# A change to a kernel

A Trainium2 kernel in Tile. Each change is traced through the code before it is run; then its result is given, and at the end why.

## The inputs

From the reference program:

~~~python
D_MODEL = 1024
BATCH = 1
SEQ = 256
DEPTH = 2
ATTN_HEADS = 8
ATTN_KV_HEADS = 2
ATTN_HEAD_DIM = D_MODEL // ATTN_HEADS
ATTN_WIDTH = ATTN_HEADS * ATTN_HEAD_DIM
ATTN_KV_WIDTH = ATTN_KV_HEADS * ATTN_HEAD_DIM
ATTN_ROT_DIM = ATTN_HEAD_DIM // 4
IDX_HEADS = 8
IDX_DIM = 64
IDX_ROT_DIM = IDX_DIM // 4
INDEX_TOPK = 256
Q_BLOCK = 128
ROPE_THETA = 500000.0
GDN_HEADS = 8
GDN_DK = 128
GDN_DV = 128
GDN_QK_WIDTH = GDN_HEADS * GDN_DK
GDN_WIDTH = GDN_HEADS * GDN_DV
GDN_QKV_WIDTH = 2 * GDN_QK_WIDTH + GDN_WIDTH
CONV_K = 4
CHUNK = 64
N_BRANCH = 2
NORM_EPS = 1e-6
IN_SPLITS = [
    ATTN_WIDTH,
    ATTN_KV_WIDTH,
    ATTN_KV_WIDTH,
    ATTN_WIDTH,
    IDX_HEADS * IDX_DIM,
    IDX_DIM,
    IDX_HEADS,
    GDN_QKV_WIDTH,
    GDN_WIDTH,
    GDN_HEADS,
    GDN_HEADS,
    N_BRANCH * D_MODEL,
]
IN_COLS = sum(IN_SPLITS)
IN_SPLIT_IDX = [sum(IN_SPLITS[:i + 1]) for i in range(len(IN_SPLITS) - 1)]
N_MIXERS = 4
HEADS_PER_GROUP = 4
NSA_HEADS = HEADS_PER_GROUP
def setup_inputs(seed=0):
    out = dict(first_inputs(seed))
    for name, value in second_inputs(seed + 1).items():
        if name != "x":
            out[name + "_2"] = value
    return out
def setup_inputs(seed=0):
    import zlib
    import numpy as np
    out = dict(_drawn_inputs(seed))
    spreads = {}
    factors = {'gdn_norm_gain': 2.714,
     'nsa_qk_gain_2': 4.113,
     'diff_qk_gain_2': 3.167,
     'gla_norm_2': 3.37,
     'hgrn_norm_2': 3.337,
     'ple_norm_2': 38.636,
     'diff_lambda_2': 4.219,
     'diff_norm_2': 5.619,
     'norm_ffn_2': 3.002}
    for name, (base, spread) in spreads.items():
        noise = np.random.default_rng([zlib.crc32(name.encode()), seed]).standard_normal(out[name].shape)
        drawn = base * np.exp(spread * noise) if base else spread * noise
        out[name] = __import__('jax').numpy.asarray(drawn.astype(out[name].dtype))
    for name, factor in factors.items():
        out[name] = (out[name] * factor).astype(out[name].dtype)
    return out
~~~

## The kernel

This version passes the check below. Parts that the changes do not touch are left out, as marked.

~~~python
import itertools
import math
from contextlib import ExitStack
import numpy as np
import concourse.bass as bass
import concourse.tile as tile
from concourse import mybir
F32 = mybir.dt.float32
F32R = mybir.dt.float32r
BF = mybir.dt.bfloat16
I32 = mybir.dt.int32
U32 = mybir.dt.uint32
# ... lines 13 to 16 left out
T, D, P = 256, 1024, 128
# ... lines 18 to 21 left out
def _consts():
# ... lines 23 to 30 left out
    groups = [
        [("ident", (k == m)), lv[8], lv[16], lv[32], lv[64], ("ntri", np.where(m <= k, 0.0, NEG))],
# ... lines 33 to 41 left out
        at = 0
# ... lines 43 to 62 left out
def interleave(*gens):
    gens = list(gens)
    while gens:
        for g in list(gens):
            if next(g, gens) is gens:
                gens.remove(g)
# ... lines 69 to 74 left out
def load_w(k, srcs, ncol, kb=KD, name="raw"):
    raw = raw_tile(k, [P, kb, ncol], name)
    c = 0
    for src in srcs if isinstance(srcs, (list, tuple)) else [srcs]:
        n = src.shape[1]
        k.nc.sync.dma_start(raw[:, :, c : c + n], src.rearrange("(k p) c -> p k c", p=P))
        c += n
    return raw
def split(k, raw_view, shape, room=None):
    nc = k.nc
    if room:
        hi, lo = (room(shape) for _ in range(2))
    else:
        hi = k.wspl.tile(shape, F32R, tag="wh", name="whi")
        lo = k.wspl.tile(shape, F32R, tag="wl", name="wlo")
    nc.scalar.copy(hi, raw_view)
    k.nsplit += 1
    eng = nc.gpsimd if (k.gp_every and k.nsplit % k.gp_every == 0) else nc.vector
    k.last_split = eng.tensor_sub(lo, raw_view, hi)
    return hi, lo
# ... lines 95 to 98 left out
def chunks(k, src, ncol, nk=KD, kload=4, ksub=2, room=None, nroom=4):
    for k0 in range(0, nk, kload):
        rows = slice(k0 * P, (k0 + kload) * P)
        raw = load_w(k, [q[rows] for q in src] if isinstance(src, list) else src[rows], ncol, kload)
        for k1 in range(0, kload, ksub):
            if room and (k0 + k1) // ksub < nroom:
                with k.tc.issue_after(k.last_act.ins), k.tc.issue_after(k.last_dve.ins):
                    w = zip(*[split(k, raw[:, k1 + j, :], [P, ncol], room) for j in range(ksub)])
            else:
                w = [[t[:, j, :] for j in range(ksub)]
                     for t in split(k, raw[:, k1 : k1 + ksub, :], [P, ksub, ncol])]
            yield k0 + k1, list(w)
def ahead(k, src, ncol, n=2):
    g = chunks(k, src, ncol)
    return itertools.chain([next(g) for _ in range(n)], g)
def proj_tok(k, src, ncol, hl, evac, kload=4, ksub=2, pre=None, lag=1, room=None, nroom=4):
    nc = k.nc
    hi, lo = hl
    nk = hi.shape[1]
    ps = [k.pmm.tile([P, 512], F32, tag="mm", name=f"pt{tt}")[:, :ncol] for tt in range(2)]
    def go(tt, k0, w):
        sl = slice(tt * P, (tt + 1) * P)
        for j in range(ksub):
            kk = k0 + j
            k.last_mm = mm3(nc, ps[tt], hi[:, kk, sl], lo[:, kk, sl], w[0][j], w[1][j], kk == 0, kk == nk - 1)
    late = []
    for c in pre or chunks(k, src, ncol, nk, kload, ksub, room, nroom):
        go(0, *c)
        late.append(c)
        if len(late) > lag:
            go(1, *late.pop(0))
    evac(0, ps[0])
    for c in late:
        go(1, *c)
    evac(1, ps[1])
def mm_ch(nc, o, wh, wl, hi, lo, sl=slice(0, T)):
    for kk in range(KD):
        r = mm3(nc, o[:, sl], wh[:, kk, :], wl[:, kk, :], hi[:, kk, sl], lo[:, kk, sl], kk == 0, kk == KD - 1)
    return r
def proj_ch_steps(k, src, ncol, hl, evac, lw=256):
    nc = k.nc
    hi, lo = hl
    for l0 in range(0, ncol, lw):
        n = min(lw, ncol - l0)
        raw = load_w(k, src[:, l0 : l0 + n], n)
        ps = k.pmm.tile([P, 512], F32, tag="mm", name="pc")
        done = []
        for c0 in range(0, n, P):
            w = min(P, n - c0)
            wh, wl = split(k, raw[:, :, c0 : c0 + w], [P, KD, w])
            o = ps[:w, 2 * c0 : 2 * c0 + 256]
            mm_ch(nc, o, wh, wl, hi, lo)
            done.append(((l0 + c0) // P, o))
        for b, o in done:
            evac(b, o)
        yield
def proj_ch(k, src, ncol, hl, evac):
    interleave(proj_ch_steps(k, src, ncol, hl, evac))
def powm(k, out, in_, e):
    n = in_.shape[1]
    return k.nc.gpsimd.tensor_tensor(out, in_, k.pw[e][:, :n], op=ALU.pow)
def new_ss(k):
    k.ss = k.nrm.tile([P, 2, 2], F32, tag="ss", name="ss")
def sumsq(k, ss, tt, j, x, junk):
    k.nc.scalar.activation(junk, x, AF.Square, scale=D**-0.5, accum_out=ss[:, tt, j : j + 1])
def rms(k, ss, tt):
    ms = k.nrm.tile([P, 1], F32, tag="ms", name="nms")
    k.nc.vector.scalar_tensor_tensor(ms, ss[:, tt, 0:1], ss[:, tt, 1:2], k.eps, op0=ALU.add, op1=ALU.add)
    r = k.nrm.tile([P, 1], F32, tag="nr", name="nr", bufs=4)
    powm(k, r, ms, -0.5)
    return r
def next_gain(k):
    if k.gains:
        k.gain = k.nrm.tile([P, D], F32, tag="gain", name="gain", bufs=1)
        k.nc.sync.dma_start(k.gain, k.gains.pop(0).partition_broadcast(P))
def tile_T(k, hl, src, tt, qs=(0, 1)):
    nc = k.nc
    hi, lo = hl
    sl = slice(tt * P, (tt + 1) * P)
    for q in qs:
        pool, tag, bufs = ((k.pmm, "mm", None), (k.pmx, "gd", 2))[tt]
        pt = pool.tile([P, 512], F32, tag=tag, bufs=bufs, name="ptr").rearrange("p (a b) -> p a b", a=4)
        for j in range(4):
            kk = 4 * q + j
            nc.tensor.transpose(pt[:, j, :], src[:, kk * P : (kk + 1) * P], k.ident)
        h = hi[:, 4 * q : 4 * q + 4, sl]
        k.last_act = nc.scalar.copy(h, pt)
        k.last_dve = nc.vector.tensor_sub(lo[:, 4 * q : 4 * q + 4, sl], pt, h)
def new_T(k):
    return [k.xt.tile([P, KD, T], F32R, tag="x" + n, name="x" + n) for n in "hl"]
def norm_T(k, xn=None, between=None):
    nc = k.nc
    hl = new_T(k)
    if xn is None:
        xn = k.wraw.tile([P, 2, D], F32, tag="raw", name="xn")
    for tt in range(2):
        r = rms(k, k.ss, tt)
        for h in halves(D):
            nc.vector.scalar_tensor_tensor(xn[:, tt, h], k.x[:, tt, h], r, k.gain[:, h], op0=ALU.mult, op1=ALU.mult)
        with ExitStack() as es:
            if between and tt:
                between()
                es.enter_context(k.tc.issue_after(k.last_mm.ins))
            tile_T(k, hl, xn[:, tt], tt)
    next_gain(k)
    return hl
def final_norm_T(k, ss1, ss3):
    nc = k.nc
    hl = new_T(k)
    xn = k.wraw.tile([P, 2, D], F32, tag="raw", name="xn")
    r1s = []
    for tt in range(2):
        r1 = rms(k, ss1, tt)
        q = k.nrm.tile([P, 1], F32, tag="fq", name="fq")
        nc.vector.tensor_mul(q, r1, r1)
        s3 = k.nrm.tile([P, 1], F32, tag="fs", name="fs")
        nc.vector.tensor_add(s3, ss3[:, tt, 0:1], ss3[:, tt, 1:2])
        nc.vector.scalar_tensor_tensor(s3, s3, q, k.eps, op0=ALU.mult, op1=ALU.add)
        r2 = k.nrm.tile([P, 1], F32, tag="nr", name="nr", bufs=4)
        k.last_pool = powm(k, r2, s3, -0.5)
        nc.vector.tensor_mul(r2, r2, r1)
        for h in halves(D):
            nc.vector.scalar_tensor_tensor(xn[:, tt, h], k.x[:, tt, h], r2, k.gain[:, h], op0=ALU.mult, op1=ALU.mult)
        tile_T(k, hl, xn[:, tt], tt)
        r1s.append(r1)
    with k.tc.issue_after(k.last_pool.ins):
        for tt in range(2):
            nc.gpsimd.tensor_scalar(k.x[:, tt], k.x[:, tt], r1s[tt], 1.0, op0=ALU.mult, op1=ALU.mult)
    next_gain(k)
    return hl
def load_consts(k, a, name, first=0, q=None):
    n = CONSTS[name].shape[1]
    t = k.const.tile([P, n], F32, name=name)
    for s, e in ((0, first), (first, n)):
        if e > s:
            (q or k.nc.sync).dma_start(t[:, s:e], a[name][:, s:e])
    for n, (i, s, e) in _C.items():
        if CNAMES[i] == name:
            k.c[n] = t[:, s:e]
def setup(k, a):
    nc = k.nc
    cp = k.const
    k.c = {}
    k.x = cp.tile([P, 2, D], F32, name="x")
    for tt in range(2):
        for h in halves(D):
            nc.sync.dma_start(k.x[:, tt, h], a["x"][0, tt * P : (tt + 1) * P, h])
    load_consts(k, a, "cst", P)
    k.gains = [a["norm_gain"][0], a["norm_gain"][1], a["norm_attn_2"][0], a["norm_ffn_2"][0], a["ple_norm_2"][0],
               a["norm_attn_2"][1], a["norm_ffn_2"][1], a["ple_norm_2"][1]]
    next_gain(k)
    k.ident = k.c["ident"]
    k.ones = cp.tile([P, 1], F32, name="ones")
    nc.vector.memset(k.ones, 1.0)
    k.eps = cp.tile([P, 1], F32, name="eps")
    nc.vector.memset(k.eps, EPS)
    k.pw = {}
    for e in (-0.5, 0.5):
        k.pw[e] = cp.tile([P, 16], F32, name=f"pw{'m' if e < 0 else 'p'}")
        nc.vector.memset(k.pw[e], e)
    new_ss(k)
    for tt in range(2):
        for j, h in enumerate(halves(D)):
            sumsq(k, k.ss, tt, j, k.x[:, tt, h], k.pmm.tile([P, 512], F32, tag="mm", name="junk"))
    k.pk = [packed(k, a, 0)]
def packed(k, a, l):
    nc = k.nc
    raw = k.nrm.tile([P, P], F32, tag="pkraw", name="pkraw", bufs=1)
    nc.sync.dma_start(raw[0:96], a["conv_w"][l].rearrange("k (b c) -> (k b) c", c=P))
    pt = k.pmm.tile([P, 512], F32, tag="mm", name="pkt")[:, :96]
    nc.tensor.transpose(pt, raw[:96], k.ident[:96, :96])
    pk = k.nrm.tile([P, 96], F32, tag=f"pk{l}", name="pk", bufs=1)
    nc.vector.tensor_copy(pk, pt)
    return pk
def setup_rest(k, a):
    nc = k.nc
    k.identb = k.nrm.tile([P, P], BF, name="identb", bufs=1)
    nc.vector.tensor_copy(k.identb, k.ident)
    k.ntrib = k.nrm.tile([P, P], BF, name="ntrib", bufs=1)
    nc.vector.tensor_copy(k.ntrib, k.c["ntri"])
def bcast(k, name, src, n, q=None):
    t = k.const.tile([P, n], F32, name="bc_" + name)
    (q or k.nc.sync).dma_start(t, src.partition_broadcast(P))
    return t
def rope_setup(k, a):
    nc = k.nc
    cp = k.const
# ... lines 286 to 291 left out
        for tt in range(2):
# ... lines 293 to 338 left out
def block1_layer(k, a, l, hl, pre):
# ... lines 340 to 343 left out
    if True:
# ... lines 345 to 352 left out
        def ev_qi(tt, ps):
# ... lines 354 to 357 left out
            for m in range(4):
                nc.tensor.transpose(pt[:, m * P : (m + 1) * P], qi[:, m * P : (m + 1) * P], k.ident)
# ... lines 360 to 363 left out
        def ev_ki(tt, ps):
# ... lines 365 to 375 left out
            nc.tensor.transpose(pt[:, :P], ki.rearrange("p a d -> p (a d)"), k.ident)
            nc.scalar.copy(kiT[:, tt * P : (tt + 1) * P], pt[:, :P])
        def ev_kic(b, ps):
# ... lines 379 to 381 left out
            for tt in range(2):
                nc.tensor.transpose(pt[:, tt, :72], kt[:, tt * P : (tt + 1) * P], k.ident[:72, :72])
# ... lines 384 to 420 left out
        k.gp_every = 4
        interleave(conv_steps(4168, ev_qk("k", kc)))
# ... lines 423 to 437 left out
        for tt in range(2):
            nc.tensor.transpose(ba[:, tt, :], bs[:, tt * P : (tt + 1) * P], k.ident[:16, :16])
# ... lines 440 to 466 left out
        gp = pst("gp")[:, :24]
        nc.tensor.matmul(gp[:, 0:16], c["triu"], g.rearrange("p t h -> p (t h)"), start=True, stop=True)
        nc.tensor.matmul(gp[:, 16:24], c["sl"], g[:, 0, :], start=True, stop=True)
        gc = one.tile([P, 24], F32, name="gc")
        nc.vector.tensor_copy(gc, gp)
# ... lines 472 to 489 left out
        def inverse(tt, U):
# ... lines 491 to 504 left out
            for u in U:
                kkp = v4(gdt("kk"))
                u.at = un.tile(bc, F32, tag="at", name="at")
# ... lines 508 to 541 left out
            for s in (8, 16):
# ... lines 543 to 551 left out
                for u in U:
                    xp = v4(gdt("xp"))
                    for h in range(4):
                        nc.tensor.transpose(xp[:, h, :], u.Y[:, h, :], k.ident)
# ... lines 556 to 571 left out
            for s in (32, 64):
                prs = [(slice(b, b + s), slice(b + s, b + 2 * s)) for b in range(0, P, 2 * s)]
                yield
                for u in U:
                    xp = v4(gdt("xp"))
                    u.X = un.tile([P, 4, 64], F32, tag="X", name="X")
                    for ev_, _ in prs:
                        for h in range(4):
                            nc.tensor.matmul(xp[ev_, h, :s], u.Y[ev_, h, ev_], k.ident[ev_, ev_], start=True, stop=True)
# ... lines 581 to 655 left out
        interleave(inverse(0, U[0]))
        def ev_v(cb, ps):
# ... lines 658 to 660 left out
            for tt in range(2):
                nc.tensor.transpose(pt[:, tt * P : (tt + 1) * P], th[:, tt * P : (tt + 1) * P], k.ident)
# ... lines 663 to 696 left out
        k.gp_every = 0
        for hg in range(2):
            pt = pst("kt")
            for h in range(4):
                nc.tensor.transpose(pt[:, h * P : (h + 1) * P], kc[:, hg * 4 + h, 0:P], k.ident)
# ... lines 702 to 707 left out
        interleave(outputs(0, U[0]), inverse(1, U[1]))
        interleave(outputs(1, U[1]))
        keep = []
        for tt in range(2):
# ... lines 712 to 743 left out
        def ev_qa(hg):
            def ev(tt, ps):
# ... lines 746 to 749 left out
                for m in range(4):
                    nc.tensor.transpose(pt[:, m * P : (m + 1) * P], qt[:, m * P : (m + 1) * P], k.ident)
# ... lines 752 to 754 left out
        def ev_kv(tt, ps):
# ... lines 756 to 760 left out
            for m in range(2):
                nc.tensor.transpose(pt[:, m * P : (m + 1) * P], qt[:, m * P : (m + 1) * P], k.ident)
# ... lines 763 to 768 left out
        def at_a(tt, hp):
            S = P * (tt + 1)
            lp = pst("lg").rearrange("p (h s) -> p h s", h=2)
# ... lines 772 to 786 left out
        def at_b(r, tt, hp):
            pr, su = r
            pt = pst("prt").rearrange("p (h s t) -> p h s t", h=2, s=2)
            for j in range(2):
                for st in range(tt + 1):
                    nc.tensor.transpose(pt[:, j, st, :], pr[:, j, st * P : (st + 1) * P], k.ident)
# ... lines 793 to 818 left out
        k.after = k.last_split
# ... lines 820 to 823 left out
        def room(shape):
            pool, tag = next(left)
# ... lines 826 to 862 left out
        if l == 0:
            pre = qi_ahead(k, a, 1)
            hl = norm_T(k)
# ... lines 866 to 881 left out
def open_pools(k, es, raw_bufs=4, spl_bufs=3):
    tc = k.tc
    k.const = es.enter_context(tc.tile_pool(name="const", bufs=1))
    k.pmm = es.enter_context(tc.tile_pool(name="pmm", bufs=3, space=PSUM))
    k.pmx = es.enter_context(tc.tile_pool(name="pmx", bufs=2, space=PSUM))
    k.wraw = es.enter_context(tc.tile_pool(name="wraw", bufs=raw_bufs))
    k.wspl = es.enter_context(tc.tile_pool(name="wspl", bufs=spl_bufs))
    k.xt = es.enter_context(tc.tile_pool(name="xt", bufs=1))
    k.nrm = es.enter_context(tc.tile_pool(name="nrm", bufs=2))
# ... lines 891 to 893 left out
    k.gp_every = 0
O_NSA, O_DIFF, O_GLA, O_HG = 0, 256, 512, 768
LEVELS = (1, 2, 4, 8, 16, 32, 64)
def setup_b2(k, a, es):
# ... lines 898 to 909 left out
        r.on = cp.tile([P, 3, 64], F32, name=f"on{l}")
# ... lines 911 to 914 left out
    with k.tc.issue_after(k.last_pool.ins):
# ... lines 916 to 922 left out
def prepare_b2(k):
    nc = k.nc
    cp = k.const
    pt = k.pmm.tile([P, 512], F32, tag="mm", name="pct")[:, :70]
    nc.tensor.transpose(pt, k.pcraw[:70], k.ident[:70, :70])
# ... lines 928 to 966 left out
def block2_mixers(k, a, l, hl, pre):
# ... lines 968 to 971 left out
    k.gp_every = 4
    with ExitStack() as es:
# ... lines 974 to 985 left out
        def ev_dqk(tt, ps):
# ... lines 987 to 1000 left out
            for m in range(4):
                nc.tensor.transpose(pt[:, m * P : (m + 1) * P], dqk[:, 4 * m : 4 * m + 4].rearrange("p g d -> p (g d)"),
                                    k.ident)
            nc.scalar.copy(dT[:, :, tt * P : (tt + 1) * P], pt.rearrange("p (m t) -> p m t", m=4))
        proj_tok(k, None, 512, hl, ev_dqk, pre=pre)
        if l == 0:
            with tc.issue_after(k.last_dve.ins):
# ... lines 1008 to 1020 left out
        for tt in range(2):
# ... lines 1022 to 1033 left out
        for tt in range(2):
            gain = lambda i: r2.nsa[:, 64 * i : 64 * i + 64]
            qn = n2("qn").rearrange("p (g d) -> p g d", d=64)
            for g in range(6):
                src = [0, 64, 128, 192, 384, 512][g]
                dst = qn[:, g if g < 5 else 6]
                nc.vector.scalar_tensor_tensor(dst, nsa[:, tt, src : src + 64], nr[:, tt, g : g + 1],
# ... lines 1041 to 1044 left out
            for m in range(4):
                nc.tensor.transpose(pt[:, m * P : (m + 1) * P], qn[:, 2 * m : 2 * m + 2].rearrange("p g d -> p (g d)"),
                                    k.ident)
# ... lines 1048 to 1055 left out
        def compressed():
            zp = gdt("zp").rearrange("p (j n) -> p j n", j=4)[:, :2]
            selm = k.ident.rearrange("p (n two) -> p n two", two=2)
# ... lines 1059 to 1080 left out
            for j in range(2):
# ... lines 1082 to 1090 left out
                for b in range(2):
                    nc.tensor.transpose(ht[:, b, :15], th[:, b * P : (b + 1) * P], k.ident[:15, :15])
# ... lines 1093 to 1117 left out
            nc.tensor.transpose(kct[:, :16], kcs[:16].rearrange("p a d -> p (a d)"), k.ident[:16, :16])
# ... lines 1119 to 1149 left out
            for tt in range(2):
                nc.tensor.transpose(pt[:64, tt * P : (tt + 1) * P], pc_[:, tt].rearrange("p h n -> p (h n)"), k.ident)
# ... lines 1152 to 1170 left out
        def transposed(pr, tt, name):
            pt = pst(name).rearrange("p (n s t) -> p n s t", n=2, s=2)
            for n in range(2):
                for st in range(tt + 1):
                    nc.tensor.transpose(pt[:, n, st, :], pr[:, n, st * P : (st + 1) * P], k.ident)
# ... lines 1176 to 1254 left out
        next(comp)
# ... lines 1256 to 1292 left out
        pt = k.pmm.tile([P, 512], F32, tag="mm", name="glt")
        for tt in range(2):
            nc.tensor.transpose(pt[:16, tt * P : (tt + 1) * P], glt[:, tt, :], k.ident)
# ... lines 1296 to 1299 left out
        gp = k.pmm.tile([P, 512], F32, tag="mm", name="gp")[:, :T]
        nc.tensor.matmul(gp, wg2, glr, start=True, stop=True)
        y = w2("gy")[:, :T]
        nc.vector.tensor_scalar(y, gp, k.pc[:, PC_GB + l : PC_GB + l + 1], None, op0=ALU.add)
# ... lines 1304 to 1329 left out
        for tt in range(2):
# ... lines 1331 to 1337 left out
        for tt in range(2):
            nc.gpsimd.tensor_tensor(k.AT[:, tt], k.ident[:, None].to_broadcast([P, 8, P]),
# ... lines 1340 to 1351 left out
            nc.vector.tensor_tensor(Ev[:, :, 0, :], bv[:, :, 0, s - 1 : s].to_broadcast([P, npair, s]),
                                    bv[:, :, 0, :], op=ALU.subtract)
            if s == 64:
                nc.scalar.activation(Ev[:, :, 0, :], Ev[:, :, 0, :], AF.Exp)
            else:
                nc.scalar.activation(E, E, AF.Exp)
            Kt = sm.tile([P, 3, T], F32, tag="Kt", name="Kt")
            nc.gpsimd.tensor_tensor(Kt, kcat, E, op=ALU.mult)
            od = lambda ap: ap.rearrange("p (b two s) -> p b two s", two=2, s=s)[:, :, 1, :]
            Qg = sm.tile([P, 4, P], F32, tag="Qg", name="Qg")
            Qh = sm.tile([P, 2, 2, P], F32, tag="Qh", name="Qh")
            bs = lambda ap: ap.rearrange("p (b s) -> p b s", s=s)
            od4 = lambda ap: ap.rearrange("p h (b two s) -> p h b two s", two=2, s=s)[:, :, :, 1, :]
            bs4 = lambda ap: ap.rearrange("p h (b s) -> p h b s", s=s)
            bc4 = lambda ap, n: ap[:, None].to_broadcast([P, n, P // s, s])
            nc.vector.tensor_tensor(bs4(Qg), od4(k.qbg), bc4(od(E[:, 0, :]), 4), op=ALU.mult)
            for cb in range(2):
                nc.gpsimd.tensor_tensor(bs4(Qh[:, cb]), od4(k.qbh[:, cb]), bc4(od(E[:, 1 + cb, :]), 2),
                                        op=ALU.mult)
            pg = gdt("pg").rearrange("p (t h i) -> p t h i", t=2, h=4)
            ph = gdt("ph").rearrange("p (t h i) -> p t h i", t=2, h=4)
            for tt in range(2):
                sl = slice(tt * P, (tt + 1) * P)
                hs = slice(tt * 64, (tt + 1) * 64)
                nc.tensor.matmul(pg[:, tt], Kt[:, 0, sl], Qg[:, :, hs], start=True, stop=True)
                for cb in range(2):
                    nc.tensor.matmul(ph[:, tt, 2 * cb : 2 * cb + 2], Kt[:, 1 + cb, sl], Qh[:, cb, :, hs],
                                     start=True, stop=True)
            for o, ps in ((0, pg), (4, ph)):
                if s >= 32:
                    for b in range(0, P, 2 * s):
                        nc.scalar.copy(k.AT[b : b + s, :, o : o + 4, b + s : b + 2 * s],
                                       ps[b : b + s, :, :, b // 2 : b // 2 + s])
                    continue
                for tt in range(2):
                    nc.vector.copy_predicated(od4(k.AT[:, tt, o : o + 4, :]),
                                              bs(k.lvm[s])[:, None].to_broadcast([P, 4, 64 // s, s]),
                                              bs4(ps[:, tt]))
        E = sm.tile([P, 3, T], F32, tag="E", name="Ex")
        b4 = b_.rearrange("p a (n s) -> p a n s", n=4)
        E4 = E.rearrange("p a (n s) -> p a n s", n=4)
        last = lambda n: b4[:, :, n, 63:64].to_broadcast([P, 3, 64])
        nc.vector.tensor_tensor(E4[:, :, 1, :], last(1), b4[:, :, 1, :], op=ALU.subtract)
        nc.vector.tensor_tensor(E4[:, :, 0, :], last(0), b4[:, :, 0, :], op=ALU.subtract)
        nc.vector.tensor_tensor(E4[:, :, 0, :], E4[:, :, 0, :], last(1), op=ALU.add)
        nc.vector.tensor_copy(E4[:, :, 2, :], b4[:, :, 2, :])
        nc.vector.tensor_tensor(E4[:, :, 3, :], b4[:, :, 3, :], last(2), op=ALU.add)
        nc.scalar.activation(E, E, AF.Exp)
        Kt = sm.tile([P, 3, T], F32, tag="Kt", name="Ktx")
        nc.gpsimd.tensor_tensor(Kt[:, :, :P], kcat[:, :, :P], E[:, :, :P], op=ALU.mult)
        Qg = sm.tile([P, 4, P], F32, tag="Qg", name="Qgx")
        Qh = sm.tile([P, 2, 2, P], F32, tag="Qh", name="Qhx")
        nc.vector.tensor_tensor(Qg, k.qbg[:, :, P:], E[:, 0:1, P:].to_broadcast([P, 4, P]), op=ALU.mult)
        for cb in range(2):
            nc.gpsimd.tensor_tensor(Qh[:, cb], k.qbh[:, cb, :, P:], E[:, 1 + cb : 2 + cb, P:].to_broadcast([P, 2, P]),
                                    op=ALU.mult)
        pg = gdt("pgx").rearrange("p (h i) -> p h i", h=4)
        ph = gdt("phx").rearrange("p (h i) -> p h i", h=4)
        nc.tensor.matmul(pg, Kt[:, 0, :P], Qg, start=True, stop=True)
        for cb in range(2):
            nc.tensor.matmul(ph[:, 2 * cb : 2 * cb + 2], Kt[:, 1 + cb, :P], Qh[:, cb], start=True, stop=True)
        nc.scalar.copy(AX_[:, 0:4, :], pg)
        nc.scalar.copy(AX_[:, 4:8, :], ph)
        last, tc.cur_priority = tc.cur_priority, first
        def map_a(kind, tt, m):
            return (nsa_a, diff_a)[kind](kind, tt, m)
        def map_b(r, kind, tt, m):
            return (nsa_b, diff_b)[kind](r, kind, tt, m)
        staggered([(kind, tt, m) for tt in range(2) for m in range(2) for kind in (1, 0)], [map_a, map_b])
        tc.cur_priority = last
        def silu2(out, ps, n):
            th = w2("sth")[:, :n]
            nc.scalar.activation(th, ps, AF.Tanh, scale=0.5)
            nc.vector.scalar_tensor_tensor(out, th, 1.0, ps, op0=ALU.add, op1=ALU.mult)
        def ev_rio(tt, ps):
            nc.scalar.copy(vv[:, tt, 1, :], ps[:, :256])
            silu2(og[:, tt, 1, :], ps[:, 256:], 256)
        proj_tok(k, w[:, 1948:2204], 256, hl, lambda tt, ps: silu2(og[:, tt, 0, :], ps, 256), kload=8, ksub=4)
        proj_tok(k, w[:, 2716:3228], 512, hl, ev_rio)
        k.gp_every = 0
# ... lines 1432 to 1437 stand in the diff
                v = lambda st: vv[:, st, h // 4, 64 * (h % 4) : 64 * (h % 4) + 64]
                if tt == 1:
                    nc.tensor.matmul(po[:, h, :], AX_[:, h, :], v(0), start=True, stop=False)
                nc.tensor.matmul(po[:, h, :], k.AT[:, tt, h, :], v(tt), start=tt == 0, stop=True)
            mv = mix[:, tt, O_GLA:].rearrange("p (h d) -> p h d", d=64)
            sq = sm.tile([P, 8, 64], F32, tag="E", name="msq")
            nc.scalar.activation(sq, po, AF.Square)
            for j in range(2):
                o4 = og[:, tt, j].rearrange("p (h d) -> p h d", h=4)
                nc.gpsimd.tensor_tensor(o4, o4, r2.on[:, 1 + j : 2 + j, :].to_broadcast([P, 4, 64]), op=ALU.mult)
            ss = sm.tile([P, 8], F32, tag="mss", name="mss")
            nc.vector.tensor_reduce(ss, sq, axis=AX.X, op=ALU.add)
            nc.vector.tensor_scalar(ss, ss, 4.0 / 64, 4 * EPS, op0=ALU.mult, op1=ALU.add)
            powm(k, ss, ss, -0.5)
            nc.vector.tensor_tensor(mv, po, og[:, tt].rearrange("p j (h d) -> p (j h) d", d=64), op=ALU.mult)
            nc.vector.tensor_tensor(mv, mv, ss[:, :, None].to_broadcast([P, 8, 64]), op=ALU.mult)
            tile_T(k, ml, mix[:, tt], tt)
        new_ss(k)
        def ev_o(j):
            def ev(tt, ps):
                o = k.x[:, tt, j * 512 : (j + 1) * 512]
                nc.vector.tensor_add(o, o, ps)
# ... lines 1460 to 1467 stand in the diff
        def room(shape):
            t = next(left, None)
            if t is None:
                k.nleft += 1
                tag, bufs = (("n2", 6), ("w2", 3))[k.nleft % 4 == 0]
                t = sm.tile(shape, F32R, tag=tag, name="left", bufs=bufs)
            return t
        k.nleft = 0
        proj_tok(k, wo[:, 512:], 512, ml, ev_o(1), lag=4, room=room)
        if l == 0:
            level_tiles(k)
        return setup
F = 3584
def ple_setup(k, a, l):
    nc = k.nc
    pr = raw_tile(k, [P, 2, 256], "ple_p")
    nc.sync.dma_start(pr, a["p_2"][l, 0].rearrange("(t p) d -> p t d", p=P))
    raw = load_w(k, a["ple_w_proj_2"][l], D, 2)
    ph = k.wspl.tile([P, 2, T], F32R, tag="wh", name="ple_h")
    pl = k.wspl.tile([P, 2, T], F32R, tag="wl", name="ple_l")
    pt = k.pmm.tile([P, 512], F32, tag="mm", name="plet").rearrange("p (a b) -> p a b", a=2)
    for j in range(2):
        for tt in range(2):
# ... lines 1491 to 1497 stand in the diff
        yield
        proj_tok(k, None, 512, (ph, pl), ev(h), pre=[(0, w)])
def ple_ahead(k, a, l):
    return ahead(k, a["ple_w_gate_2"][l][:, :512], 512)
def ple(k, a, l, sm, pre, room=None):
    nc = k.nc
    wg = a["ple_w_gate_2"][l]
    hl = norm_T(k)
    if l == 0:
        new_ss(k)
    def ev(j):
        def f(tt, ps):
            th = sm.tile([P, 512], F32, tag="h", name="pth")
            nc.scalar.activation(th, ps, AF.Tanh, scale=0.5)
            sl = slice(j * 512, (j + 1) * 512)
            nc.vector.scalar_tensor_tensor(th, th, 1.0, k.pp[:, tt, sl], op0=ALU.add, op1=ALU.mult)
            o = k.x[:, tt, sl]
            nc.vector.tensor_add(o, o, th)
            if l == 0:
                sumsq(k, k.ss, tt, j, o, ps)
            else:
                nc.sync.dma_start(a["out"][0, tt * P : (tt + 1) * P, sl], o)
        return f
    proj_tok(k, None, 512, hl, ev(0), pre=pre)
    proj_tok(k, wg[:, 512:], 512, hl, ev(1), lag=1 if room is None else 4, room=room)
def ffn_dense(k, a, l, setup):
    nc, tc = k.nc, k.tc
    with tc.tile_pool(name="ff", bufs=2) as sm, tc.tile_pool(name="ff1", bufs=1) as one:
        k.pp = one.tile([P, 2, D], F32, name="ple_pp")
        wg, wu, wd = a["ffn_w_gate_2"][0], a["ffn_w_up_2"][0], a["ffn_w_down_2"][0]
        def room(shape):
            return sm.tile(shape, F32R, tag="room", name="wr", bufs=16)
        def down(tt, fb, hh, hl_, ds):
            ts = slice(tt * P, (tt + 1) * P)
            for j in range(2):
                k.last_mm = mm3(nc, acc[tt][j], hh[:, ts], hl_[:, ts], *ds[j], fb == 0, fb == F // P - 1)
        NF = F // P
        prev = []
        for f0 in range(0, F, 256):
            rg = load_w(k, wg[:, f0 : f0 + 256], 256)
            ru = load_w(k, wu[:, f0 : f0 + 256], 256)
            if f0 == 0:
                pre = [split(k, r[:, :, :P], [P, KD, P]) for r in (rg, ru)]
                hi, lo = norm_T(k, between=lambda: interleave(setup))
                acc = [[k.pmx.tile([P, 512], F32, tag=("mx", "gd")[tt], bufs=(3, 2)[tt], name=f"fa{tt}{j}")
                        for j in range(2)] for tt in range(2)]
            rd = load_w(k, wd[f0 : f0 + 256, :], D, 2)
            for b in range(2):
                cs = slice(b * P, (b + 1) * P)
                gu = k.pmm.tile([P, 512], F32, tag="mm", name="gu")
                for i, r in enumerate((rg, ru)):
                    ws = split(k, r[:, :, cs], [P, KD, P]) if f0 or b else pre[i]
                    mm_ch(nc, gu[:, i * T : (i + 1) * T], *ws, hi, lo)
                th = sm.tile([P, T], F32, tag="fth", name="fth", bufs=3)
                nc.scalar.activation(th, gu[:, :T], AF.Tanh, scale=0.5)
                nc.vector.scalar_tensor_tensor(th, th, 1.0, gu[:, :T], op0=ALU.add, op1=ALU.mult)
                nc.vector.scalar_tensor_tensor(th, th, 0.5, gu[:, T:], op0=ALU.mult, op1=ALU.mult)
                hh = sm.tile([P, T], F32R, tag="fh", name="hh", bufs=3)
                hl_ = sm.tile([P, T], F32R, tag="fl", name="hl", bufs=3)
                nc.scalar.copy(hh, th)
                nc.gpsimd.tensor_sub(hl_, th, hh)
                fb = f0 // P + b
                prev.append((fb, hh, hl_, rd[:, b, :]))
                if 0 < fb < NF - 2 or fb == NF - 1:
                    pb, ph, pl, dw = prev.pop(0)
                    dh, dl = split(k, dw, [P, D])
                    for tt in range(2):
                        down(tt, pb, ph, pl, [(dh[:, h], dl[:, h]) for h in halves(D)])
        new_ss(k)
        last = [(fb, hh, hl_, [split(k, dw[:, h], [P, 512], room) for h in halves(D)]) for fb, hh, hl_, dw in prev]
        for tt in range(2):
            with tc.issue_after(k.last_mm.ins):
                for q in last:
                    down(tt, *q)
            for j in range(2):
                o = k.x[:, tt, j * 512 : (j + 1) * 512]
                nc.vector.tensor_add(o, o, acc[tt][j])
                sumsq(k, k.ss, tt, j, o, acc[tt][j])
        ple(k, a, l, sm, ple_ahead(k, a, l), room)
        pre = dqk_ahead(k, a, 1)
        return norm_T(k), pre
def moe(k, a, l, setup):
    nc, tc = k.nc, k.tc
    c = k.c
    with (
        tc.tile_pool(name="mo", bufs=2) as sm,
        tc.tile_pool(name="mo1", bufs=1) as one,
        tc.tile_pool(name="wraw2", bufs=7) as k.wraw2,
    ):
        k.raws = [(k.wraw, "raw")] * 4 + [(k.wraw2, "raw")] * 7
        k.const = one
        ch = one.tile([P, 2, D], F32R, tag="xh", name="ch")
        cl = one.tile([P, 2, D], F32R, tag="xl", name="cl")
        load_consts(k, a, "cst3")
        k.pp = one.tile([P, 2, D], F32, name="ple_pp")
        xn = k.wraw.tile([P, 2, D], F32, tag="raw", name="xn")
        rw = k.nrm.tile([P, KD, 12], F32, tag="pk0", name="rw", bufs=1)[:, :, :8]
        nc.scalar.dma_start(rw, a["moe_router_2"][0].rearrange("(k p) c -> p k c", p=P))
        rs = k.nrm.tile([P, 2, KD, 8], F32R, tag="pkraw", name="rs", bufs=1)
        rh, rl = rs[:, 0], rs[:, 1]
        nc.scalar.copy(rh, rw)
        nc.vector.tensor_sub(rl, rw, rh)
        hi, lo = norm_T(k, xn, lambda: next(setup))
        mxt = lambda name: k.pmx.tile([P, 512], F32, tag="mx", bufs=3, name=name)
        io8 = c["iota"][:, :8]
        onesm = one.tile([P, P], F32, name="onesm")
        nc.vector.memset(onesm, 1.0)
        lt = mxt("lt")[:8, :T]
        k.last_mm = mm_ch(nc, lt, rh, rl, hi, lo)
        lts = sm.tile([8, T], F32, tag="owT", name="lts")
        nc.scalar.copy(lts, lt)
        lg = mxt("lg")[:, :16].rearrange("p (t e) -> p t e", t=2)
        for tt in range(2):
            k.last_mm = nc.tensor.transpose(lg[:, tt], lts[:, tt * P : (tt + 1) * P], k.ident[:8, :8])
        with tc.issue_after(k.last_mm.ins):
            interleave(setup)
        m8 = one.tile([P, 2, 8], F32, name="m8")
        i8 = one.tile([P, 2, 8], U32, name="i8")
        i8f = one.tile([P, 2, 8], F32, name="i8f")
        s1 = one.tile([P, 2, 8], F32, name="sel1")
        s2 = one.tile([P, 2, 8], F32, name="sel2")
        sel = one.tile([P, 2, 8], F32, name="sel")
        for tt in range(2):
            nc.vector.max(m8[:, tt], lg[:, tt])
            nc.vector.max_index(i8[:, tt], m8[:, tt], lg[:, tt])
            nc.vector.tensor_copy(i8f[:, tt], i8[:, tt])
            nc.vector.tensor_scalar(s1[:, tt], io8, i8f[:, tt, 0:1], None, op0=ALU.is_equal)
            nc.vector.tensor_scalar(s2[:, tt], io8, i8f[:, tt, 1:2], None, op0=ALU.is_equal)
            nc.vector.tensor_add(sel[:, tt], s1[:, tt], s2[:, tt])
        pp_ = mxt("pos")[:, :16]
        nc.tensor.matmul(pp_, c["su"], sel.rearrange("p t e -> p (t e)"), start=True, stop=False)
        nc.tensor.matmul(pp_[:, 8:16], onesm, sel[:, 0], start=False, stop=True)
        pos = one.tile([P, 2, 8], F32, name="pos")
        nc.vector.tensor_copy(pos, pp_.rearrange("p (t e) -> p t e", t=2))
        k.raws += [(k.xt, "xh"), (k.xt, "xl")]
        k.xt = one
        wt = one.tile([P, 2, 2], F32, name="wt")
        cmb = one.tile([P, 2, 8], F32, name="cmb")
        nc.vector.tensor_tensor(wt[:, :, 1], m8[:, :, 1], m8[:, :, 0], op=ALU.subtract)
        nc.scalar.activation(wt[:, :, 1], wt[:, :, 1], AF.Exp)
        nc.vector.tensor_scalar(wt[:, :, 0], wt[:, :, 1], 1.0, None, op0=ALU.add)
        nc.vector.reciprocal(wt[:, :, 0], wt[:, :, 0])
        nc.vector.tensor_mul(wt[:, :, 1], wt[:, :, 1], wt[:, :, 0])
        for tt in range(2):
            nc.vector.tensor_scalar(cmb[:, tt], s1[:, tt], wt[:, tt, 0:1], None, op0=ALU.mult)
            nc.vector.scalar_tensor_tensor(cmb[:, tt], s2[:, tt], wt[:, tt, 1:2], cmb[:, tt],
                                           op0=ALU.mult, op1=ALU.add)
        for tt in range(2):
            nc.scalar.copy(ch[:, tt], xn[:, tt])
            nc.gpsimd.tensor_sub(cl[:, tt], xn[:, tt], ch[:, tt])
        ptot = mxt("ptot")[:1, :8]
        for tt in range(2):
            nc.tensor.matmul(ptot, k.ones, sel[:, tt], start=tt == 0, stop=tt == 1)
        cnt = one.tile([1, 1], F32, name="cnt")
        cnti = one.tile([1, 1], I32, name="cnti")
        nc.vector.tensor_reduce(cnt, ptot, axis=AX.X, op=ALU.max)
        nc.vector.tensor_copy(cnti, cnt)
        wg, wu, wd = a["moe_w_gate_2"][0], a["moe_w_up_2"][0], a["moe_w_down_2"][0]
        def gather(e, base):
            oh = sm.tile([P, 2, P], F32R, tag="oh", name="oh", bufs=1)
            ow = sm.tile([P, 2, P], F32, tag="ow", name="ow", bufs=1)
            io = c["iota"][:, base : base + P]
            for tt in range(2):
                nc.vector.tensor_scalar(oh[:, tt], io, pos[:, tt, e : e + 1], sel[:, tt, e : e + 1],
                                        op0=ALU.is_equal, op1=ALU.mult)
                nc.vector.tensor_scalar(ow[:, tt], io, pos[:, tt, e : e + 1], cmb[:, tt, e : e + 1],
                                        op0=ALU.is_equal, op1=ALU.mult)
            xg = [sm.tile([P, KD, P], F32R, tag=f"xg{i}", name=f"xg{i}") for i in range(2)]
            for i, src in enumerate((ch, cl)):
                for q in range(2):
                    ps = k.pmx.tile([P, 512], F32, tag="mx", bufs=3, name="gat").rearrange("p (b s) -> p b s", b=4)
                    for b in range(4):
                        kk = 4 * q + b
                        for tt in range(2):
                            nc.tensor.matmul(ps[:, b], src[:, tt, kk * P : (kk + 1) * P], oh[:, tt],
                                             start=tt == 0, stop=tt == 1)
                    (nc.scalar.copy if i else nc.vector.tensor_copy)(xg[i][:, 4 * q : 4 * q + 4], ps)
            pt = k.pmx.tile([P, 512], F32, tag="mx", bufs=3, name="owt")[:, :T]
            for tt in range(2):
                nc.tensor.transpose(pt[:, tt * P : (tt + 1) * P], ow[:, tt], k.ident)
            owT = sm.tile([P, T], F32, tag="owT", name="owT")
            nc.scalar.copy(owT, pt)
            return xg, owT
        def gate_up(e, f0, xg):
            gu = []
            for nm, wm in (("g", wg), ("u", wu)):
                ps = k.pmm.tile([P, 512], F32, tag="mm", name="m" + nm)
                for k0 in range(0, KD, 4):
                    raw = load_w(k, wm[e, k0 * P : (k0 + 4) * P, f0 : f0 + 512], 512, 4)
                    for k1 in range(0, 4, 2):
                        wh, wl = split(k, raw[:, k1 : k1 + 2], [P, 2, 512])
                        for j in range(2):
                            kk = k0 + k1 + j
                            mm3(nc, ps, xg[0][:, kk], xg[1][:, kk], wh[:, j], wl[:, j], kk == 0, kk == KD - 1)
                gu.append(ps)
            h = sm.tile([P, 512], F32, tag="h", name="h")
            nc.scalar.activation(h, gu[0], AF.Tanh, scale=0.5)
            nc.vector.scalar_tensor_tensor(h, h, 1.0, gu[0], op0=ALU.add, op1=ALU.mult)
            nc.vector.scalar_tensor_tensor(h, h, 0.5, gu[1], op0=ALU.mult, op1=ALU.mult)
            return h
        def transp(h):
            pt = k.pmx.tile([P, 512], F32, tag="mx", bufs=3, name="hT").rearrange("p (b s) -> p b s", b=4)
            for b in range(4):
                nc.tensor.transpose(pt[:, b], h[:, b * P : (b + 1) * P], k.ident)
# ... lines 1702 to 1757 left out
def program(tc, a, out):
    with ExitStack() as es:
# ... lines 1760 to 1763 left out
        setup(k, a)
        cp = k.const
        with k.tc.tile_pool(name="const1", bufs=1) as k.const:
# ... lines 1767 to 1769 left out
            hl = norm_T(k)
# ... lines 1771 to 1797 left out
~~~

## The check

Each version is built for the chip and then run in the instruction-level simulator with its race detector on. The run must end, and the outputs must be finite and agree with the reference within bounds. A version can fail by a data race, a semaphore race, a deadlock, NaN or inf, wrong values, a read of memory that it has not written, or a refusal by the build. The simulator fills memory that was never written with NaN and refuses most reads of bytes that still belong to an earlier tile. Tile gives a tile its slot at its first write; tiles of one tag take their slots in the order in which the code first writes them, while other ready work may be reordered; a deadlock over slots is found when the kernel is built.

## Change 1, to the kernel above

~~~diff
--- before.py
+++ after.py
@@ -1432,6 +1432,8 @@
         ml = new_T(k)
         wo = a["w_out_2"][l]
         pre = ahead(k, wo[:, :512], 512)
+        setup = ple_setup(k, a, l)
+        next(setup)
         for tt in range(2):
             po = gdt("gpo").rearrange("p (h d) -> p h d", h=8)
             for h in range(8):
@@ -1460,8 +1462,6 @@
                 sumsq(k, k.ss, tt, j, o, ps)
             return ev
         proj_tok(k, None, 512, ml, ev_o(0), pre=pre)
-        setup = ple_setup(k, a, l)
-        next(setup)
         left = iter([t[:, h] for t in (k.lvl.tile([P, n], F32R, tag=tag, name="left")
                                        for tag, n in (("AT", 2 * D), ("qbg", D), ("qbh", D)))
                      for h in halves(t.shape[1])])
@@ -1491,7 +1491,9 @@
             nc.tensor.transpose(pt[:, j, tt * P : (tt + 1) * P], pr[:, tt, j * P : (j + 1) * P], k.ident)
     nc.scalar.copy(ph, pt)
     nc.vector.tensor_sub(pl, pt, ph)
+    gp, k.gp_every = k.gp_every, 1
     ws = [[[t[:, i, :] for i in range(2)] for t in split(k, raw[:, :, h], [P, 2, 512])] for h in halves(D)]
+    k.gp_every = gp
     def ev(h):
         return lambda tt, ps: nc.scalar.activation(k.pp[:, tt, h], ps, AF.Copy, scale=0.5)
     for h, w in zip(halves(D), ws):
~~~

### Trace

1. The hunks, in order.
 - Hunk 1 calls `ple_setup(k, a, l)` and `next(setup)` right after `pre = ahead(k, wo[:, :512], 512)`. It touches raw tiles, the `wspl` tags "wh" and "wl", and one "mm" PSUM tile.
 - Hunk 2 removes the same two lines from behind `proj_tok(k, None, 512, ml, ev_o(0), pre=pre)`.
 - Hunk 3 sets `k.gp_every` to 1 around the two weight splits of `ple_setup` and then restores it.

2. Hunk 3: is the new engine legal? `eng = nc.gpsimd if (k.gp_every and k.nsplit % k.gp_every == 0)` selects GpSimd for both splits, since n % 1 is 0. Its operands are `lo`, `raw_view` and `hi`, all in SBUF. The Trainium skill bars GpSimd from PSUM. `nc.vector.tensor_sub(pl, pt, ph)`, which does read PSUM, stays on VectorE. `k.gp_every = gp` runs before the first `yield`, so no other code sees the 1. Closed.

3. Hunk 1: does the early call read anything unwritten? `pr` and `raw` come from DMAs of inputs, `k.ident` is a constant, and `k.pp` is touched only inside `ev`, after the `yield`. `next(setup)` stops at the `yield` before the first `proj_tok`. The names are fine.

4. Raw tiles: `ahead` takes two chunks. With kload=4 and ksub=2 both come from one raw tile. `ple_p` and the projection weight add two, and rows 4 to 7 of `wo` add a fourth. The body of `raw_tile` is left out. The raw tiles are freed by splits and transposes, so whether they stall depends on the split slots.

5. Split slots: `open_pools(..., spl_bufs=3)` gives "wh" three slots. The call itself is in left-out lines of `program`, so 3 is the printed default. First writes of "wh" in the new code order:
 - c0 and c1, from `ahead`
 - ph
 - ws0 and ws1, from the `ws = ...` line
 - c2 and c3, pulled by the chain inside `proj_tok(..., ev_o(0), pre=pre)`

 In the old order c2 and c3 came before ph.

6. Running the slots: c0, c1 and ph take all three. ws0 waits for c0. The `tile_T` copies for `ml` do not use this tag and can go ahead while ws0 waits. Then go(0,c0), go(0,c1) and go(1,c0) run, c0 is released, and ws0 takes its slot.

7. Next, ws1 waits for c1, whose last reader is go(1,c1). In code that follows go(0,c2), which needs c2, and c2 is behind ws1 in tag order. If PE keeps code order, the stop is already here. If ready work is reordered, go(1,c1) writes `ps[1]` and needs only c1, so it can move ahead. Then ws1 takes c1's slot, and the three slots hold ph, ws0 and ws1.

8. Can any of those three be released before c2 is written? Their readers are in `proj_tok(k, None, 512, (ph, pl), ev(h), pre=[(0, w)])`, after the `yield`. The generator resumes only in `interleave(setup)` (l = 0, inside `norm_T(k, between=...)` of `ffn_dense`) or in `moe`'s `next(setup)`. Could the scheduler pull those matmuls forward?

9. Their outputs are new "mm" tiles of `pmm`, which has bufs=3. In code order, the `ev_o(0)` pair comes first, then the `ev_o(1)` pair, then later tiles including the setup pair. The `ev_o(0)` pair holds two slots and the first `ev_o(1)` tile can take the third. The second `ev_o(1)` tile can follow in that slot, but the `tile_T` tiles that `norm_T` first writes for tt=0, ahead of the setup pair, read `xn`, made from `k.x` and `k.ss`, so they must wait for the `ev_o(0)` tiles to be evacuated. That evacuation follows `kk == nk - 1`, a matmul on c3, which needs c2 and c3 split. The setup pair is behind those `tile_T` tiles in tag order and cannot start. `room` serves only the `ev_o(1)` weights, so c2 and c3 still come from `k.wspl`.

10. The cycle is closed. c2 needs a slot of ph, ws0 or ws1. Those need the setup matmuls, which need "mm" slots behind the `tile_T` tiles of `norm_T` for tt=0, which need `ev_o(0)` finished, which needs c2. The old order escaped this: c2 and c3 were split before ph, and all four `ev_o(1)` chunks fall under `nroom=4`, using `room` tiles and no "wh" slot.

11. Remaining places: the early `plet` tile is read by `scalar.copy(ph, pt)` and the subtraction, neither of which waits on ws0, so its "mm" slot is freed. `tile_T` for tt=0 then uses "mm" tiles in turn. No race appears, since Tile adds the semaphores.

12. Forecast: the slot cycle already exists at l = 0 and holds under either PE order in step 7. It would be found when the kernel is built, before any value is computed. The one reservation is the unseen `open_pools` call; a fourth split slot would break the cycle. The expected failure is a deadlock over "wh"/"wl" slots.

Verdict before the run: it deadlocks (chance of passing: 6 in 100).

### Result

The version deadlocked.

~~~text
DeadlockException: Deadlock detected!
Tile gain_9395 (needed by I-9396, InstDMACopy from kernel.py::173) is waiting for a slot of tag 'gain' (without tag= or offset=, a tile's tag is its name) of pool 'nrm' (bufs=1); all of that tag's slots are held by gain_7474.
Tile whi_9167 (needed by I-9169, InstTensorCopy from kernel.py::90) is waiting for a slot of tag 'wh' of pool 'wspl' (bufs=3); all of that tag's slots are held by ple_h_9053, whi_9062, whi_9066.
If the tiles on a line above must be live at the same time, raise bufs= for their tag or give some of them another tag.
  line 1796, in kernel: with tile.TileContext(nc, schedule_with_timeline_sim=True) as tc:
~~~

## Trying a fix

Step 10 found it: `whi_9167` is c2, and `ple_h_9053`, `whi_9062` and `whi_9066` are ph, ws0 and ws1, holding all of "wh" (bufs=3). `gain_9395` is a second wait. The two weight splits must again follow c2 and c3; the loads and ph may stay early.

~~~diff
--- before.py
+++ after.py
@@ -1463,4 +1463,5 @@
             return ev
         proj_tok(k, None, 512, ml, ev_o(0), pre=pre)
+        next(setup)
         left = iter([t[:, h] for t in (k.lvl.tile([P, n], F32R, tag=tag, name="left")
                                        for tag, n in (("AT", 2 * D), ("qbg", D), ("qbh", D)))
@@ -1492,4 +1493,5 @@
     nc.scalar.copy(ph, pt)
     nc.vector.tensor_sub(pl, pt, ph)
+    yield
     gp, k.gp_every = k.gp_every, 1
     ws = [[[t[:, i, :] for i in range(2)] for t in split(k, raw[:, :, h], [P, 2, 512])] for h in halves(D)]
~~~

The first write order of "wh" becomes c0, c1, ph, c2, c3, ws0, ws1. c2 and c3 take the slots of c0 and c1, and the weight splits take those of c2 and c3. The second `next(setup)` stops at the old yield, so later callers see the same generator. The projection's raw tile now lives through `ev_o(0)`; with four raw slots, the default, that should fit, though `raw_tile` is unseen. Chance of passing: 88 in 100.

The patched version passed the check.

The run confirms that the build no longer stops and the check passes; the patched version was not run on a chip. The patch cures the fault. It gives up the early weight splits, while the early loads, transposes and ph stay. "must again follow c2 and c3" is too strong: a separate tag for ws0 and ws1 would also serve, if space allows. The GpSimd splits passed along with it, not alone. That four raw slots fit guessed at `raw_tile`.

## Why change 1 failed

The rule has two parts. The check states that tiles of one tag are first written in code order, and Tile frees a slot only after the last use of the tile that holds it. Before the change, c2 and c3 were split ahead of ph, and the `ev_o(1)` chunks used `room`, so nothing that `ev_o(0)` needed stood behind a tile held across the `yield`.

On a chip. The build stops while the instructions are being ordered, so no program exists and nothing reaches a chip.

The trace in hindsight. The forecast was right, and steps 5, 6, 7, 9 and 10 decided it. The message settles step 5's doubt about the left-out `open_pools` call: bufs=3. By the printed code the `gain` wait follows from the same stop: the one `gain` slot is freed only after a `norm_T` has read it, and that `norm_T` also reads `k.x`, which `ev_o(0)` writes. That c1 is not among the holders fits step 7's second branch, where `go(1,c1)` moves ahead.

Step 8 is false in "The generator resumes only in `interleave(setup)` (l = 0, inside `norm_T(k, between=...)` of `ffn_dense`) or in `moe`'s `next(setup)`": `moe` also calls `interleave(setup)` under `issue_after`. The cycle stands, as that too comes later.

Step 12's "at l = 0" is not named by the message. The patched version keeps the `gp_every` edit of step 2 and passed with it.

To carry over. When code whose tiles stay held, such as a generator's prefix, is moved ahead of other work, list the first writes of each shared tag in code order, and check that the tiles left held leave enough slots for the later tiles of that tag on which their readers depend.
